# A change to a kernel

A Trainium2 kernel in Tile for eight cores. Each change is traced through the code before it is run; then its result is given, and at the end why.

## The inputs

From the reference program:

~~~python
D_MODEL = 1024
BATCH = 1
SEQ = 256
DEPTH = 2
GRID_W = 64
CTX_LEN = 256
D_FF = 2816
MIX_W = D_MODEL
A_W = MIX_W // 2
B_W = MIX_W - A_W
GMLP_GROUPS = 4
GMLP_CH = A_W // GMLP_GROUPS
GMLP_CHUNK = 128
HGRN_HEADS = 4
HGRN_K = B_W // HGRN_HEADS
HGRN_V = B_W // HGRN_HEADS
HGRN_CHUNK = 64
IN_W = 2 * A_W + 5 * B_W
N_MOD = 9
EPS = 1e-6
POS_THETA = 10000.0
kernel_name = "hybrid_gmlp_hgrn2_diffusion_trunk"
_first_inputs = setup_float32
_narrow_inputs = setup_float32
~~~

The reference program's inputs, by name, type and shape, before any split over the cores:

~~~text
x: bfloat16 [1, 256, 1024]
c: bfloat16 [1, 1024]
ctx: bfloat16 [1, 256, 1024]
c_ctx: bfloat16 [1024]
w_ada: bfloat16 [2, 1024, 9216]
b_ada: bfloat16 [2, 9216]
norm_ffn1_g: bfloat16 [2, 1024]
norm_mix_g: bfloat16 [2, 1024]
norm_ffn2_g: bfloat16 [2, 1024]
ffn1_w1: bfloat16 [2, 1024, 2816]
ffn1_w3: bfloat16 [2, 1024, 2816]
ffn1_w2: bfloat16 [2, 2816, 1024]
ffn2_w1: bfloat16 [2, 1024, 2816]
ffn2_w3: bfloat16 [2, 1024, 2816]
ffn2_w2: bfloat16 [2, 2816, 1024]
w_in: bfloat16 [2, 1024, 3584]
w_out: bfloat16 [2, 1024, 1024]
gmlp_ws: bfloat16 [2, 4, 128, 128]
gmlp_bs: bfloat16 [2, 4, 128]
gmlp_norm_g: bfloat16 [2, 512]
hgrn_lb_fwd: bfloat16 [2, 512]
hgrn_lb_bwd: bfloat16 [2, 512]
hgrn_norm_g: bfloat16 [2, 512]
norm_final_g: bfloat16 [1024]
~~~

## The kernel

This version passes the check below.

~~~python
import numpy as np
import ml_dtypes
import concourse.bass as bass
from concourse import mybir
BF = mybir.dt.bfloat16
F16 = mybir.dt.float16
F32 = mybir.dt.float32
ACT = mybir.ActivationFunctionType
ALU = mybir.AluOpType
GROUPS = [list(range(8))]
ALL = ("core_a", "core_b", "hbm")
QUAD = ("core_a", "core_b")
D = 1024
FF = 352
LEVELS = [64, 32, 16, 8, 4, 2, 1]
CLAMP = -40.0
RP = 258
MP = 130
LAT, CTX = 0, 1
ORDER = """
C.g L.g W.3 C.u0 A.late A.B0 C.u1 C.u2 C.d C.e
L.u0 L.u1 C.s L.u2 C.g C.b0 L.d L.e
C.zt C.zf L.s C.st C.hg L.g C.su L.b0 W.2 C.sc0 L.zt C.sc1 L.zf C.po C.sp L.st A.C0 L.hg L.su C.si W.3 L.sc0 L.sc1 C.wo L.po C.g L.sp W.3 L.si
C.u0 C.u1 L.wo L.g C.u2 A.A1 C.d C.e
L.u0 L.u1 C.s L.u2 A.B1 C.g L.d L.e
C.u0 C.u1 L.s C.u2 L.g C.b1 C.d C.e
L.u0 L.u1 C.s L.u2 C.g L.b1 L.d L.e
C.zt W.3 L.s C.st C.su L.g A.C1 W.6 L.zt L.zf W.6 L.st L.hg L.su W.6 L.sc0 W.3 L.sc1 W.3 L.po L.sp W.2 L.si W.12 L.wo W.4
L.g W.8 L.u0 L.u1 L.u2 L.d L.e W.8 L.s
"""
def input_shard_spec():
    s3 = (None, None, ALL)
    return {
        "x": s3,
        "ctx": s3,
        "norm_ffn1_g": (None, ALL),
        "norm_mix_g": (None, ALL),
        "norm_ffn2_g": (None, ALL),
        "ffn1_w1": s3,
        "ffn1_w3": s3,
        "ffn1_w2": (None, ALL, None),
        "ffn2_w1": s3,
        "ffn2_w3": s3,
        "ffn2_w2": (None, ALL, None),
        "w_out": s3,
        "gmlp_ws": (None, QUAD, None, None),
        "gmlp_bs": (None, QUAD, None),
        "gmlp_norm_g": (None, QUAD),
        "hgrn_lb_fwd": (None, QUAD),
        "hgrn_lb_bwd": (None, QUAD),
        "hgrn_norm_g": (None, QUAD),
        "norm_final_g": (ALL,),
    }
def _tables():
    n = 128
    idx = np.arange(n)
    cf = np.zeros((n, 8, n), np.float16)
    cb = np.zeros((n, 8, n), np.float16)
    mask = np.zeros((n, 2, 512), np.float32)
    for l, m in enumerate(LEVELS):
        for t in range(n):
            a = t // (2 * m) * 2 * m
            mid = a + m
            if t < mid:
                cf[t + 1:mid, l, t] = 1
                cb[t:mid, l, t] = 1
            else:
                cf[mid:t + 1, l, t] = 1
                cb[mid:t, l, t] = 1
        jf = jb = 0
        for b in range(n // (2 * m)):
            a = b * 2 * m
            for o in range(m):
                mask[a:a + m, 0, l * 64 + b * m + o] = 1
                mask[a + m:a + 2 * m, 1, l * 64 + b * m + o] = 1
    for t in range(n):
        cf[:t + 1, 7, t] = 1
        cb[t:, 7, t] = 1
    for j in range(64):
        mask[j, 0, 448 + j] = 1
        mask[64 + j, 1, 448 + j] = 1
    cef = (idx[:, None] > idx[None, :]).astype(np.float16)
    ceb = (idx[:, None] < idx[None, :]).astype(np.float16)
    t16 = np.concatenate([cf.reshape(n, -1), cb.reshape(n, -1), cef, ceb], axis=1)
    tbf = mask.reshape(n, -1).astype(ml_dtypes.bfloat16)
    ident = np.eye(n, dtype=ml_dtypes.bfloat16)
    rows = np.repeat(np.arange(4), 64).astype(np.float32)
    cols = np.tile(np.arange(64), 4).astype(np.float32)
    q = D // 4
    freq = (10000.0 ** (-np.arange(q, dtype=np.float32) / q)).astype(np.float32)
    ar = rows[:, None] * freq[None]
    ac = cols[:, None] * freq[None]
    pos = np.concatenate([np.sin(ar), np.cos(ar), np.sin(ac), np.cos(ac)], axis=-1)
    pos = np.ascontiguousarray(pos.T.astype(np.float32))
    flags = np.zeros((8, 128, 2), np.float32)
    for r in range(8):
        flags[r, :, 0] = r % 2
        flags[r, :, 1] = 1 - r % 2
    return t16, tbf, ident, pos, flags
ISSUE = {}
class K:
    def __init__(self, tc, ins, out):
        self.tc, self.nc, self.ins, self.out = tc, tc.nc, ins, out
        self.last_pe = None
    def t(self, shape, dt, name, bufs=None, tag=None):
        kw = {} if bufs is None else {"bufs": bufs}
        return self.sb.tile(shape, dt, name=name, tag=tag or name, **kw)
    def ps(self, tag, shape=(128, 512), dt=F32):
        return self.pp[tag].tile(list(shape), dt, name=tag, tag=tag)
    def pe(self, inst):
        if self.last_pe is not None:
            self.tc.add_manual_dep(
                inst.ins, self.last_pe,
                mybir.DependencyInfo(mybir.DependencyClass.NoSync, mybir.DependencyReason.DATA),
                reason="PE order")
        self.last_pe = inst.ins.name
        return inst
    def mm(self, *a, **kw):
        return self.pe(self.nc.tensor.matmul(*a, **kw))
    def tr(self, *a, **kw):
        return self.pe(self.nc.tensor.transpose(*a, **kw))
    def sigma(self, out, z, tmp, np_=128, ln_out=None):
        a = self.nc.scalar.activation
        a(tmp, z, ACT.Exp, scale=-1.0)
        ln_out = tmp if ln_out is None else ln_out
        a(ln_out, tmp, ACT.Ln, bias=self.one[:np_])
        a(out, ln_out, ACT.Exp, scale=-1.0)
    def rsqrt(self, out, in_, n, np_=128):
        a = self.nc.scalar.activation
        a(out, in_, ACT.Ln, scale=1.0 / n, bias=self.eps[:np_])
        a(out, out, ACT.Exp, scale=-0.5)
    def exchange(self, name, parts):
        with self.tc.collective(replica_groups=GROUPS, shared_outs=[p[0] for p in parts],
                                sems=len(parts), stream=name) as cc:
            incs = []
            for sem, (dst, src, kind, pat) in zip(cc.sems, parts):
                incs.append(cc.remote_dma_broadcast_einops(dst, src, remote_sem=sem, **{kind: pat}))
            for sem, inc, p in zip(cc.sems, incs, parts):
                cc.wait_inc(sem, inc, acquire=[p[0]])
    def setup(self):
        nc, ins = self.nc, self.ins
        t16, tbf, ident, pos, flags = _tables()
        d_t16 = nc.inline_tensor(t16, name="tab16")
        d_tbf = nc.inline_tensor(tbf, name="tabbf")
        d_id = nc.inline_tensor(ident, name="tabid")
        d_pos = nc.inline_tensor(pos, name="tabpos")
        d_fl = nc.inline_tensor(flags, name="tabflags")
        self.wq = []
        self.wA, self.wB, self.wC, self.w13, self.w2, self.win, self.wo = {}, {}, {}, {}, {}, {}, {}
        rowsA = self.t([32, 128], BF, "rowsA")
        nc.sync.dma_start(rowsA[0:8, :], ins["c"].rearrange("o (k p) -> (o k) p", p=128))
        nc.sync.dma_start(rowsA[8:16, :], ins["c_ctx"].rearrange("(k p) -> k p", p=128))
        xrow = {}
        for s, nm in ((CTX, "ctx"), (LAT, "x")):
            xr = self.t([128, 2, 128], BF, f"xrow{s}")
            nc.sync.dma_start(xr[:], ins[nm].rearrange("o (a p) f -> p (o a) f", p=128))
            xrow[s] = xr
        self.load_w13(0, 1, (0,), nc.scalar)
        self.ident = self.t([128, 128], BF, "ident")
        nc.scalar.dma_start(self.ident[:], d_id[:, :])
        nc.scalar.dma_start(rowsA[16:18, :], ins["norm_ffn1_g"][:, :])
        nc.scalar.preload_act_table_set("natural_log_exp_and_others")
        pid = nc.partition_id()
        self.pid = pid
        self.head = nc.s_assert_within(pid >> 1, 0, 3)
        self.partner = nc.s_assert_within(pid + 1 - (pid & 1) * 2, 0, 7)
        self.one = self.t([128, 1], F32, "one")
        nc.vector.memset(self.one[:], 1.0)
        self.eps = self.t([128, 1], F32, "eps")
        nc.vector.memset(self.eps[:], 1e-6)
        self.ones_bf = self.t([128, 128], BF, "ones_bf")
        nc.vector.memset(self.ones_bf[:], 1.0)
        self.ones_f16 = self.t([128, 1], F16, "ones_f16")
        nc.vector.memset(self.ones_f16[:], 1.0)
        self.load_ada(0, "A")
        nc.scalar.dma_start(rowsA[18:20, :], self.bias_rows(0, "A"))
        post = self.t([128, 256], F32, "post", None, "a")
        nc.sync.dma_start(post[:], d_pos[bass.ds(pid * 128, 128), :])
        self.load_w13(0, 1, (4,))
        rowsB = self.t([32, 128], BF, "rowsB")
        self.bcol = {(0, "A"): (0, 18)}
        r = 0
        for l, part, n in ((0, "B", 3), (0, "C", 4), (1, "A", 2), (1, "B", 3), (1, "C", 4)):
            nc.sync.dma_start(rowsB[r:r + n, :], self.bias_rows(l, part))
            self.bcol[l, part] = (1, r)
            r += n
        self.gpos = {}
        for nm in ("mix", "ffn2", "gmlp", "hgrn"):
            src = ins[f"norm_{nm}_g" if nm in ("mix", "ffn2") else f"{nm}_norm_g"]
            nc.sync.dma_start(rowsB[r:r + 2, :], src[:, :])
            self.gpos[nm] = r
            r += 2
        nc.sync.dma_start(rowsB[r:r + 1, :], ins["norm_final_g"].rearrange("(o f) -> o f", o=1))
        self.gfcol = r
        nb = r + 1
        self.load_ada(0, "B")
        self.load_w2(0, 1)
        fl = self.t([128, 2], F32, "flags")
        nc.sync.dma_start(fl[:], d_fl[bass.ds(pid, 1), :, :].rearrange("o p f -> p (o f)"))
        self.phi, self.nphi = fl[:, 0:1], fl[:, 1:2]
        lbraw = self.t([128, 2, 2, 128], BF, "lbraw")
        for d, nm in enumerate(("hgrn_lb_fwd", "hgrn_lb_bwd")):
            nc.gpsimd.dma_start(lbraw[:, d], ins[nm][:, :].partition_broadcast(128))
        self.bs = self.t([128, 2, 128], BF, "bs")
        nc.gpsimd.dma_start(self.bs[:], ins["gmlp_bs"].rearrange("l o t -> (l o) t").partition_broadcast(128))
        self.load_win(0)
        self.tab16 = self.t([128, 2304], F16, "tab16")
        self.wdma(self.tab16[:], d_t16[:, :])
        self.tabbf = self.t([128, 1024], BF, "tabbf")
        self.wdma(self.tabbf[:], d_tbf[:, :])
        wsr = self.t([128, 2, 128], BF, "wsr")
        nc.sync.dma_start(wsr[:], ins["gmlp_ws"].rearrange("l o t s -> t (l o) s"))
        self.load_ada(0, "C")
        self.load_wo(0)
        self.load_w13(0, 2)
        self.load_w2(0, 2)
        self.load_ada(1, "A")
        self.load_w13(1, 1)
        self.load_ada(1, "B")
        self.load_w2(1, 1)
        self.load_win(1)
        self.load_ada(1, "C")
        self.load_wo(1)
        self.load_w13(1, 2)
        self.load_w2(1, 2)
        self.x = {}
        for s in (LAT, CTX):
            px = self.ps("sm", (128, 1024), BF)
            for a in range(2):
                self.tr(px[:, a * 128:(a + 1) * 128], xrow[s][:, a, :], self.ident[:])
            xt = self.t([128, 256], F32, f"x{s}", 2)
            if s == LAT:
                nc.vector.tensor_tensor(xt[:], px[:, :256], post[:], op=ALU.add)
            else:
                nc.vector.tensor_copy(xt[:], px[:, :256])
            self.x[s] = xt
        self.junk = self.t([128, 512], BF, "junk")
        nc.vector.memset(self.junk[:], 1.0)
        zc = self.t([16, 128], F32, "c_z")
        nc.vector.tensor_scalar(zc[:], rowsA[0:16, :], CLAMP, None, op0=ALU.max)
        tm = self.t([16, 128], F32, "c_t")
        sg = self.t([16, 128], F32, "c_s")
        self.sigma(sg[:], zc[:], tm[:], 16)
        scr = self.t([16, 128], BF, "c_o")
        nc.vector.tensor_tensor(scr[:], rowsA[0:16, :], sg[:], op=ALU.mult)
        pt = self.ps("sm", (128, 512), BF)
        self.tr(pt[:, :16], scr[:], self.ident[0:16, 0:16])
        self.sc = self.t([128, 8, 2], BF, "sc")
        nc.vector.tensor_copy(self.sc[:], pt[:, 0:16].rearrange("p (s k) -> p k s", s=2))
        pt = self.ps("sm", (128, 512), BF)
        self.tr(pt[:, :20], rowsA[0:20, :], self.ident[0:20, 0:20])
        colsA = self.t([128, 20], F32, "colsA")
        nc.vector.tensor_copy(colsA[:], pt[:, :20])
        self.mods = {}
        self.bcols = {0: colsA}
        self.do_ada(0, "A")
        self.mb = {}
        self.lateargs = (rowsB, nb, lbraw, wsr)
    def late_setup(self):
        nc = self.nc
        rowsB, nb, lbraw, wsr = self.lateargs
        pt = self.ps("sm", (128, 512), BF)
        self.tr(pt[:, :nb], rowsB[0:nb, :], self.ident[0:nb, 0:nb])
        colsB = self.t([128, 32], F32, "colsB")
        nc.vector.tensor_copy(colsB[:, :nb], pt[:, :nb])
        self.bcols[1] = colsB
        self.half8 = self.t([8, 2, 128], BF, "half8")
        for h, f in enumerate((self.nphi, self.phi)):
            nc.vector.tensor_scalar(self.half8[:, h], self.ones_bf[0:8, :], f[0:8], None, op0=ALU.mult)
        z = self.t([128, 2, 128], F32, "lb_z", None, "zf")
        nc.vector.tensor_tensor(z[:], lbraw[:, :, 1, :], lbraw[:, :, 0, :], op=ALU.subtract)
        nc.vector.tensor_scalar(z[:], z[:], CLAMP, None, op0=ALU.max)
        tm2 = self.t([128, 2, 128], F32, "lb_t", None, "lt")
        self.lb = self.t([128, 2, 128], F32, "lb")
        self.sigma(self.lb[:], z[:], tm2[:])
        self.omlb = self.t([128, 2, 128], F32, "omlb")
        nc.vector.tensor_scalar(self.omlb[:], self.lb[:], -1.0, 1.0, op0=ALU.mult, op1=ALU.add)
        self.wsT = self.t([128, 2, 128], BF, "wsT")
        for l in range(2):
            p = self.ps("sm", (128, 1024), BF)
            self.tr(p[:, :128], wsr[:, l, :], self.ident[:])
            nc.vector.tensor_copy(self.wsT[:, l, :], p[:, :128])
    def wdma(self, out, in_):
        ins = self.nc.sync.dma_start(out, in_).ins
        if len(self.wq) >= 3:
            self.tc.add_manual_dep(
                ins, self.wq[-3].name,
                mybir.DependencyInfo(mybir.DependencyClass.Sync, mybir.DependencyReason.DATA),
                reason="weight loads in turn")
        self.wq.append(ins)
    def bias_rows(self, l, part):
        b, pid = self.ins["b_ada"], self.pid
        if part == "A":
            return b[l].rearrange("(j f) -> j f", f=1024)[0:2, bass.ds(pid * 128, 128)]
        n, base = {"B": (384, 2048), "C": (512, 5120)}[part]
        return b[l, bass.ds(pid * n + base, n)].rearrange("(j p) -> j p", p=128)
    def gcol(self, which, l):
        if which == "ffn1":
            return self.bcols[0][:, 16 + l:17 + l]
        c = self.gpos[which] + l
        return self.bcols[1][:, c:c + 1]
    def load_ada(self, l, part):
        src, pid = self.ins["w_ada"][l], self.pid
        if part == "A":
            w = self.t([128, 8, 256], BF, "wA")
            for j in (1, 0):
                self.wdma(w[:, :, j * 128:(j + 1) * 128],
                          src[:, bass.ds(pid * 128 + j * 1024, 128)].rearrange("(k p) c -> p k c", p=128))
            self.wA[l] = w
            return
        n, base = {"B": (384, 2048), "C": (512, 5120)}[part]
        w = self.t([128, 8, n], BF, f"w{part}")
        for k in range(0, 8, 4):
            self.wdma(w[:, k:k + 4],
                      src[k * 128:(k + 4) * 128, bass.ds(pid * n + base, n)].rearrange("(k p) c -> p k c", p=128))
        (self.wB if part == "B" else self.wC)[l] = w
    def load_w13(self, l, f, ks=(0, 4), eng=None):
        if 0 in ks:
            self.w13[l, f] = self.t([128, 8, 2 * FF], BF, f"w13_{f}")
        w = self.w13[l, f]
        for k in ks:
            for h, nm in enumerate((f"ffn{f}_w1", f"ffn{f}_w3")):
                dst = w[:, k:k + 4, h * FF:(h + 1) * FF]
                src = self.ins[nm][l, k * 128:(k + 4) * 128, :].rearrange("(k p) c -> p k c", p=128)
                if eng is None:
                    self.wdma(dst, src)
                else:
                    eng.dma_start(dst, src)
    def load_w2(self, l, f):
        w2 = self.t([128, 3, 1024], BF, f"w2_{f}")
        src = self.ins[f"ffn{f}_w2"]
        self.wdma(w2[:, 0:2, :], src[l, 0:256, :].rearrange("(k p) c -> p k c", p=128))
        self.wdma(w2[:96, 2, :], src[l, 256:352, :])
        self.w2[l, f] = w2
    def load_win(self, l):
        w = self.t([128, 8, 896], BF, "win")
        for j, blk in enumerate((3, 4, 5, 1, 0, 2, 6)):
            self.wdma(
                w[:, :, j * 128:(j + 1) * 128],
                self.ins["w_in"][l, :, bass.ds(self.head * 128 + blk * 512, 128)].rearrange(
                    "(k p) c -> p k c", p=128))
        self.win[l] = w
    def load_wo(self, l):
        w = self.t([128, 8, 128], BF, "wo")
        self.wdma(w[:], self.ins["w_out"][l].rearrange("(k p) c -> p k c", p=128))
        self.wo[l] = w
    def do_ada(self, l, part):
        nc = self.nc
        w, n = {"A": (self.wA, 2), "B": (self.wB, 3), "C": (self.wC, 4)}[part]
        w = w[l]
        bi, off = self.bcol[l, part]
        p = self.ps("sm")
        for j in range(n):
            for k in range(8):
                self.mm(p[:, 2 * j:2 * j + 2], w[:, k, j * 128:(j + 1) * 128], self.sc[:, k, :],
                                 start=(k == 0), stop=(k == 7))
        m = self.t([128, n, 2], F32, f"msend{part}{l}")
        nc.vector.tensor_tensor(m[:], p[:, :2 * n].rearrange("p (j s) -> p j s", s=2),
                                self.bcols[bi][:, off:off + n].unsqueeze(2).broadcast_to([128, n, 2]), op=ALU.add)
        if part == "A":
            self.mods[l, part] = (None, m)
            return
        g = self.t([128, 8 * n, 2], F32, f"mods{part}{l}")
        self.exchange("mods", [(g[:].rearrange("p (r j) s -> p r (j s)", r=8), m[:].rearrange("p j s -> p (j s)"),
                                "repeat", "R p f -> S p R f")])
        own = self.t([128, n, 2], F32, f"own{part}{l}")
        nc.vector.tensor_copy(
            own[:], g[:].rearrange("p (m k) s -> p m k s", k=8)[:, :, bass.ds(self.pid, 1), :].rearrange(
                "p m o s -> p (m o) s"))
        self.mods[l, part] = (g, own)
    def mod_part(self, l, j):
        part, base = ("A", 0) if j < 2 else (("B", 2) if j < 5 else ("C", 5))
        return self.mods[l, part], j - base
    def mod_own(self, l, j, s):
        (g, own), jj = self.mod_part(l, j)
        return own[:, jj, s:s + 1]
    def mod_all(self, l, j, s):
        (g, own), jj = self.mod_part(l, j)
        return g[:, jj * 8:(jj + 1) * 8, s:s + 1]
    def sq_row(self, s):
        nc = self.nc
        sq = self.t([128, 256], BF, "sq")
        nc.scalar.activation(sq[:], self.x[s][:], ACT.Square)
        p = self.ps("sm")
        self.mm(p[0:1, :256], self.ones_bf[:, 0:1], sq[:], start=True, stop=True)
        row = self.t([1, 2, 256], BF, f"row{s}")
        nc.vector.tensor_copy(row[:, 0], p[0:1, :256])
        nc.vector.tensor_tensor(row[:, 1], p[0:1, :256], row[:, 0], op=ALU.subtract)
        return row
    def gscale(self, l, site, s):
        nc = self.nc
        gs = self.t([128, 1], F32, f"gs{s}", 2)
        j = {"ffn1": 1, "mix": 4, "ffn2": 7}[site]
        nc.vector.scalar_tensor_tensor(gs[:], self.mod_own(l, j, s), 1.0, self.gcol(site, l), op0=ALU.add, op1=ALU.mult)
        return gs
    def gather_ffn(self, l, site, s):
        nc = self.nc
        shift = {"ffn1": 0, "ffn2": 6}[site]
        xs = self.t([128, 257], BF, f"xs{s}")
        with self.tc.high_priority():
            gs = self.gscale(l, site, s)
            nc.vector.tensor_copy(xs[:, 256:257], self.mod_own(l, shift, s))
            nc.vector.tensor_scalar(xs[:, 0:256], self.x[s][:], gs[:], None, op0=ALU.mult)
            row = self.sq_row(s)
            rv = self.t([128, 8, RP], BF, f"xg{s}")
            rows = self.t([8, 2, 256], BF, f"rows{s}")
            self.exchange(f"s{s}", [
                (rv[:, :, 0:257], xs[:], "repeat", "R p f -> S p R f"),
                (rows[:].rearrange("p a f -> p (a f)"), row[:].rearrange("p a f -> p (a f)"), "repeat", "R p f -> S (R p) f"),
            ])
        return rv, rows
    def ffn(self, l, f, s):
        nc = self.nc
        site = f"ffn{f}"
        rv, rows = self.gather_ffn(l, site, s)
        yield "g"
        w, w2 = self.w13[l, f], self.w2[l, f]
        hid = self.t([128, 3, 256], BF, f"hid{s}")
        for j in range(3):
            m = 128 if j < 2 else 96
            pa = []
            for h in range(2):
                p = self.ps("mm")
                for k in range(8):
                    c0 = h * FF + j * 128
                    self.mm(p[:m, :257], w[:, k, c0:c0 + m], rv[:, k, 0:257], start=(k == 0), stop=(k == 7))
                pa.append(p)
            p1, p3 = pa
            if j == 0:
                with self.tc.high_priority():
                    pr = self.ps("sm")
                    for a in range(2):
                        self.mm(pr[:, :256], self.ones_bf[0:8, :], rows[:, a], start=(a == 0), stop=(a == 1))
                    r = self.t([128, 256], F32, f"rbc{s}")
                    self.rsqrt(r[:], pr[:, :256], D)
            y1 = self.t([128, 256], BF, "y1_", 3)
            nc.vector.tensor_tensor(y1[:m], p1[:m, :256], r[:m], op=ALU.mult)
            zc = self.t([128, 256], BF, "zc_", 3)
            nc.vector.tensor_scalar(zc[:m], y1[:m], p1[:m, 256:257], CLAMP, op0=ALU.add, op1=ALU.max)
            tm = self.t([128, 256], F32, "tm_", 3)
            sg = self.t([128, 256], BF, "sg_", 3)
            self.sigma(sg[:m], zc[:m], tm[:m], m)
            y3 = self.t([128, 256], BF, "y3_", 3)
            nc.vector.tensor_tensor(y3[:m], p3[:m, :256], r[:m], op=ALU.mult)
            w3 = self.t([128, 256], BF, "w3_", 3)
            nc.vector.scalar_tensor_tensor(w3[:m], y3[:m], p3[:m, 256:257], zc[:m], op0=ALU.add, op1=ALU.mult)
            nc.vector.tensor_tensor(hid[:m, j, :], w3[:m], sg[:m], op=ALU.mult)
            yield f"u{j}"
        snd = self.t([128, 8, 256], BF, f"asend{s}")
        pd = [self.ps("mm") for o in range(4)]
        def down(o, i, js):
            c0 = (2 * o + i) * 128
            for j in js:
                m = 128 if j < 2 else 96
                self.mm(pd[o][:, i * 256:(i + 1) * 256], w2[:m, j, c0:c0 + 128], hid[:m, j, :],
                        start=(j == 0), stop=(j == 2))
        for o in range(4):
            down(o, 0, (0, 1))
        for o in range(4):
            down(o, 0, (2,))
            down(o, 1, (0, 1, 2))
            dst = snd[:, 2 * o:2 * o + 2, :].rearrange("p a b -> p (a b)")
            if o % 2 == 0:
                nc.scalar.copy(dst, pd[o][:])
            else:
                nc.vector.tensor_copy(dst, pd[o][:])
            if o == 1:
                yield "d"
        rcv = self.t([128, 8, 256], BF, f"arecv{s}", 2, f"rcv{s}")
        self.exchange(f"s{s}", [(rcv[:], snd[:], "rearrange", "R p S f -> S p R f")])
        yield "e"
        gate = {1: 2, 2: 8}[f]
        with self.tc.high_priority():
            gh = self.t([128, 1], F32, f"gh{s}", 2)
            nc.vector.tensor_scalar(gh[:], self.mod_own(l, gate, s), 0.5, None, op0=ALU.mult)
            p = self.ps("mm")
            for k in range(8):
                self.mm(p[:, :256], self.ident[:], rcv[:, k, :], start=(k == 0), stop=(k == 7))
            self.update(s, p[:, :256], gh[:])
        yield "s"
    def update(self, s, psum, col):
        xn = self.t([128, 256], F32, f"x{s}", 2)
        self.nc.vector.scalar_tensor_tensor(xn[:], psum, col, self.x[s][:], op0=ALU.mult, op1=ALU.add)
        self.x[s] = xn
    def mixer_bias(self, l, s):
        nc = self.nc
        sh = self.t([128, 8, 1], BF, f"shb{s}")
        nc.vector.tensor_copy(sh[:], self.mod_all(l, 3, s))
        p = self.ps("mm")
        for k in range(8):
            self.mm(p[:], sh[:, k, :].broadcast_to([128, 128]), self.win[l][:, k, 0:512], start=(k == 0), stop=(k == 7))
        b = self.t([128, 512], F32, f"mbias{s}")
        nc.scalar.copy(b[:], p[:])
        self.mb[l, s] = b
    def mixer(self, l, s, full):
        nc = self.nc
        xs = self.t([128, 4, 256], BF, "xsm", 2)
        rv = self.t([128, 8, MP], BF, f"xm{s}")
        rows = self.t([8, 2, 256], BF, f"rows{s}")
        with self.tc.high_priority():
            gs = self.gscale(l, "mix", s)
            nc.vector.tensor_scalar(xs[:], self.x[s][:].unsqueeze(1).broadcast_to([128, 4, 256]), gs[:], None,
                                    op0=ALU.mult)
            row = self.sq_row(s)
            nc.vector.tensor_copy(rv[:, :, 128:129], self.mod_all(l, 3, s))
            self.exchange(f"s{s}", [
                (rv[:, :, 0:128], xs[:].rearrange("p d (h t) -> p (d h) t", h=2), "rearrange", "R p S f -> S p R f"),
                (rows[:].rearrange("p a f -> p (a f)"), row[:].rearrange("p a f -> p (a f)"), "repeat", "R p f -> S (R p) f"),
            ])
        yield "g"
        mb = self.mb[l, s]
        with self.tc.high_priority():
            p = self.ps("sm")
            ha = [(h, a) for h in range(2) for a in range(2)]
            for n_, (h, a) in enumerate(ha):
                self.mm(p[:, 0:128], self.half8[:, h], rows[:, a, h * 128:(h + 1) * 128], start=(n_ == 0), stop=(n_ == 3))
            for n_, (h, a) in enumerate(ha):
                self.mm(p[:, 128:129], rows[:, a, h * 128:(h + 1) * 128], self.half8[:, h, 0:1], start=(n_ == 0),
                        stop=(n_ == 3))
            rr = self.t([128, 129], F32, f"rm{s}")
            self.rsqrt(rr[:], p[:, 0:129], D)
            rbc, rcol = rr[:, 0:128], rr[:, 128:129]
            w = self.win[l]
            n = 512 if full else 384
            pt = self.ps("mm")
            for k in range(8):
                self.mm(pt[:, :n], rv[:, k, 0:128], w[:, k, 0:n], start=(k == 0), stop=(k == 7))
            zf = self.t([128, 256], F32, "zf")
            nc.vector.scalar_tensor_tensor(zf[:], pt[:, 0:256], rcol, mb[:, 0:256], op0=ALU.mult, op1=ALU.add)
            nc.vector.tensor_scalar(zf[:], zf[:], CLAMP, None, op0=ALU.max)
            v = self.t([128, 128], BF, f"v{s}")
            nc.vector.scalar_tensor_tensor(v[:], pt[:, 256:384], rcol, mb[:, 256:384], op0=ALU.mult, op1=ALU.add)
            if full:
                y = self.t([128, 4, 128], BF, f"y{s}")
                nc.vector.scalar_tensor_tensor(y[:, 0], pt[:, 384:512], rcol, mb[:, 384:512], op0=ALU.mult, op1=ALU.add)
            lt = self.t([128, 256], F32, "lt")
            gate = self.t([128, 256], F32, "gate")
            gl = self.t([128, 256], F16, f"gl{s}")
            if l == 0:
                self.sigma(gate[:], zf[:], lt[:], ln_out=gl[:])
                gsign = -1.0
            else:
                self.sigma(gate[:], zf[:], lt[:])
                nc.vector.tensor_tensor(gate[:], gate[:], self.omlb[:].rearrange("p d k -> p (d k)"), op=ALU.mult)
                nc.vector.tensor_tensor(gate[:], gate[:], self.lb[:].rearrange("p d k -> p (d k)"), op=ALU.add)
                nc.scalar.activation(gl[:], gate[:], ACT.Ln)
                gsign = 1.0
            kt = self.t([128, 256], BF, f"kt{s}")
            nc.vector.tensor_scalar(kt[:], gate[:], -1.0, 1.0, op0=ALU.mult, op1=ALU.add)
        yield "zt"
        if full:
            pz = self.ps("mm")
            for j in range(3):
                for k in range(8):
                    self.mm(pz[:, j * 129:(j + 1) * 129], w[:, k, 512 + j * 128:640 + j * 128], rv[:, k, 0:129],
                                     start=(k == 0), stop=(k == 7))
            pzv = pz[:, :387].rearrange("p (j t) -> p j t", t=129)
            nc.vector.tensor_tensor(y[:, 1:4], pzv[:, :, 0:128], rbc.unsqueeze(1).broadcast_to([128, 3, 128]), op=ALU.mult)
            for j in (1, 2, 0):
                nc.vector.tensor_scalar(y[:, j + 1], y[:, j + 1], pzv[:, j, 128:129], None, op0=ALU.add)
            a = self.t([128, 4, 128], F32, "a")
            c0 = 1.5957691216057308
            c1 = 0.044715 * c0
            tm = self.t([128, 4, 128], F32, "atm")
            sg = self.t([128, 4, 128], BF, "asg")
            nc.vector.tensor_scalar(a[:, 2:4], y[:, 2:4], CLAMP, None, op0=ALU.max)
            nc.scalar.activation(tm[:, 2:4], a[:, 2:4], ACT.Exp, scale=-1.0)
            nc.vector.tensor_tensor(a[:, 0:2], y[:, 0:2], y[:, 0:2], op=ALU.mult)
            nc.vector.scalar_tensor_tensor(a[:, 0:2], a[:, 0:2], c0 / c1, y[:, 0:2], op0=ALU.add, op1=ALU.mult)
            nc.vector.tensor_scalar(a[:, 0:2], a[:, 0:2], CLAMP / c1, None, op0=ALU.max)
            nc.scalar.activation(tm[:, 0:2], a[:, 0:2], ACT.Exp, scale=-c1)
            nc.scalar.activation(tm[:], tm[:], ACT.Ln, bias=self.one[:])
            nc.scalar.activation(sg[:], tm[:], ACT.Exp, scale=-1.0)
            g = self.t([128, 4, 128], BF, f"g{s}")
            nc.vector.tensor_tensor(g[:], y[:], sg[:], op=ALU.mult)
            yield "zf"
        with self.tc.high_priority():
            pe = self.ps("sm")
            tail = self.tab16[:, 2048:2304]
            for d in range(2):
                self.mm(pe[:, d * 128:(d + 1) * 128], tail[:, d * 128:(d + 1) * 128], gl[:, d * 128:(d + 1) * 128],
                                 start=True, stop=True)
                self.mm(pe[:, 256 + d:257 + d], gl[:, d * 128:(d + 1) * 128], self.ones_f16[:], start=True, stop=True)
            usnd = self.t([128, 258], BF, f"usnd{s}")
            ee = self.t([128, 256], BF, "ee")
            nc.scalar.activation(ee[:], pe[:, 0:256], ACT.Exp, scale=gsign)
            dd = self.t([128, 2], F32, f"dd{s}")
            nc.scalar.activation(dd[:], pe[:, 256:258], ACT.Exp, scale=gsign)
            nc.vector.tensor_copy(usnd[:, 256:258], dd[:])
            nc.vector.tensor_tensor(ee[:], ee[:], kt[:], op=ALU.mult)
        yield "st"
        if full:
            kT, Es = self.decays(s, gl, kt, gsign)
            yield "hg"
        with self.tc.high_priority():
            pu = self.ps("sm")
            for d in range(2):
                self.mm(pu[:, d * 128:(d + 1) * 128], ee[:, d * 128:(d + 1) * 128], v[:], start=True, stop=True)
            uown = self.t([128, 256], F32, f"uown{s}")
            nc.vector.tensor_copy(usnd[:, 0:256], pu[:, 0:256])
            nc.scalar.copy(uown[:], pu[:, 0:256])
            ug = self.t([128, 8, 258], BF, f"ug{s}", 2, f"rcv{s}")
            self.exchange(f"s{s}", [(ug[:], usnd[:], "repeat", "R p f -> S p R f")])
            par = self.t([128, 258], F32, f"par{s}")
            nc.vector.tensor_copy(par[:], ug[:, bass.ds(self.partner, 1), :].rearrange("p o f -> p (o f)"))
        z = dict(rv=rv, rbc=rbc, rcol=rcol, pt=pt, mb=mb, v=v, gl=gl, kt=kt, gsign=gsign, uown=uown, par=par, dd=dd)
        if full:
            z.update(g=g, kT=kT, Es=Es)
        if s == CTX:
            self.s0 = self.ctx_state(z)
        yield "su"
        if full:
            yield from self.mixer_rest(l, s, z)
    def decays(self, s, gl, kt, gsign):
        nc = self.nc
        pk = self.ps("sm", (128, 1024), BF)
        for d in range(2):
            self.tr(pk[:, d * 128:(d + 1) * 128], kt[:, d * 128:(d + 1) * 128], self.ident[:])
        kT = self.t([128, 3, 128], BF, f"kT{s}")
        nc.vector.tensor_copy(kT[:, 0:2].rearrange("p a b -> p (a b)"), pk[:, 0:256])
        nc.vector.tensor_tensor(kT[:, 2], kT[:, 0], kT[:, 1], op=ALU.add)
        Es = []
        for d in range(2):
            E = self.t([128, 8, 128], BF, "E", 2)
            for h in range(2):
                pd = self.ps("mm")
                self.mm(pd[:], gl[:, d * 128:(d + 1) * 128],
                        self.tab16[:, d * 1024 + h * 512:d * 1024 + (h + 1) * 512], start=True, stop=True)
                nc.scalar.activation(E[:, 4 * h:4 * h + 4].rearrange("p a b -> p (a b)"), pd[:], ACT.Exp,
                                     scale=gsign)
            Es.append(E)
        return kT, Es
    def ctx_state(self, z):
        nc = self.nc
        par, uown, dd = z["par"], z["uown"], z["dd"]
        co = self.t([128, 4], F32, "ctxco")
        out = []
        for d in range(2):
            first = (self.nphi, self.phi)[d]
            other = (self.phi, self.nphi)[d]
            nc.vector.scalar_tensor_tensor(co[:, 2 * d:2 * d + 1], par[:, 256 + d:257 + d], first, other,
                                           op0=ALU.mult, op1=ALU.add)
            nc.vector.scalar_tensor_tensor(co[:, 2 * d + 1:2 * d + 2], dd[:, d:d + 1], other, first,
                                           op0=ALU.mult, op1=ALU.add)
            st = self.t([128, 128], F32, f"sctx{d}")
            nc.vector.tensor_scalar(st[:], uown[:, d * 128:(d + 1) * 128], co[:, 2 * d:2 * d + 1], None, op0=ALU.mult)
            nc.vector.scalar_tensor_tensor(st[:], par[:, d * 128:(d + 1) * 128], co[:, 2 * d + 1:2 * d + 2], st[:],
                                           op0=ALU.mult, op1=ALU.add)
            out.append(st)
        return out
    def state_in(self, s, z, s0):
        nc = self.nc
        par = z["par"]
        res = []
        for d in range(2):
            first = (self.nphi, self.phi)[d]
            other = (self.phi, self.nphi)[d]
            si = self.t([128, 128], BF, f"sin{s}{d}")
            if s0 is None:
                nc.vector.tensor_scalar(si[:], par[:, d * 128:(d + 1) * 128], other, None, op0=ALU.mult)
            else:
                c = self.t([128, 1], F32, f"sinc{d}")
                nc.vector.scalar_tensor_tensor(c[:], par[:, 256 + d:257 + d], other, first, op0=ALU.mult, op1=ALU.add)
                tmp = self.t([128, 128], F32, f"sint{d}")
                nc.vector.tensor_scalar(tmp[:], par[:, d * 128:(d + 1) * 128], other, None, op0=ALU.mult)
                nc.vector.scalar_tensor_tensor(si[:], s0[d][:], c[:], tmp[:], op0=ALU.mult, op1=ALU.add)
            res.append(si)
        return res
    def mixer_rest(self, l, s, z):
        nc = self.nc
        g = z["g"]
        vg, uT, qT, ogT = g[:, 0], g[:, 1], g[:, 2], g[:, 3]
        kT, Es = z["kT"], z["Es"]
        Q = []
        AA = self.t([128, 2, 512], BF, "AA", 2)
        for d in range(2):
            E = Es[d]
            kk = self.t([128, 7, 128], BF, "KK", 2)
            nc.vector.tensor_tensor(kk[:], E[:, 0:7], kT[:, d:d + 1].broadcast_to([128, 7, 128]), op=ALU.mult)
            qq = self.t([128, 8, 128], BF, "QQ", 4)
            nc.vector.tensor_tensor(qq[:], E[:], qT.unsqueeze(1).broadcast_to([128, 8, 128]), op=ALU.mult)
            psc = self.ps("mm")
            for i, m in enumerate(LEVELS):
                rhs = qq[:, i].rearrange("p (b h m) -> p b h m", h=2, m=m)[:, :, 1 - d, :]
                self.mm(psc[:, i * 64:(i + 1) * 64].rearrange("p (b m) -> p b m", m=m), kk[:, i], rhs,
                        start=True, stop=True)
            self.mm(psc[:, 448:512], kT[:, 2], qT[:, d * 64:(d + 1) * 64], start=True, stop=True)
            nc.vector.tensor_tensor(AA[:, d], psc[:], self.tabbf[:, d * 512:(d + 1) * 512], op=ALU.mult)
            Q.append(qq)
            yield f"sc{d}"
        po = self.ps("mm")
        v = z["v"]
        self.mm(po[:, 0:128].rearrange("p (d t) -> p d t", d=2), v[:], AA[:, :, 448:512], start=True, stop=False,
                         skip_group_check=True)
        for d in range(2):
            for i, m in enumerate(LEVELS):
                o = po[:, 0:128].rearrange("p (b h m) -> p b h m", h=2, m=m)[:, :, 1 - d, :]
                self.mm(o, v[:], AA[:, d, i * 64:(i + 1) * 64].rearrange("p (b m) -> p b m", m=m),
                                 start=False, stop=False, skip_group_check=True)
        yield "po"
        ms = self.t([128, 2, 128], BF, f"ms{s}")
        vsq = self.t([128, 128], F32, "vsq")
        vss = self.t([128, 1], F32, "vss")
        nc.scalar.activation(vsq[:], vg, ACT.Square, accum_out=vss[:])
        vrs = self.t([128, 1], F32, "vrs")
        self.rsqrt(vrs[:], vss[:], 128)
        vn = self.t([128, 128], BF, "vn")
        nc.vector.tensor_scalar(vn[:], vg, vrs[:], None, op0=ALU.mult)
        pg = self.ps("sm")
        self.mm(pg[:, 0:128], vn[:], self.wsT[:, l, :], start=True, stop=True)
        sv = self.t([128, 128], BF, "sv")
        nc.vector.scalar_tensor_tensor(sv[:], pg[:, 0:128], self.gcol("gmlp", l), self.bs[:, l, :], op0=ALU.mult, op1=ALU.add)
        nc.vector.tensor_tensor(ms[:, 0], sv[:], uT, op=ALU.mult)
        yield "sp"
        sin = self.state_in(s, z, None if s == CTX else self.s0)
        for d in range(2):
            self.mm(po[:, 0:128], sin[d][:], Q[d][:, 7, :], start=False, stop=(d == 1), skip_group_check=True)
        osq = self.t([128, 128], BF, "osq")
        nc.scalar.activation(osq[:], po[:, 0:128], ACT.Square)
        pn = self.ps("sm")
        self.mm(pn[:, 0:128], self.ones_bf[:], osq[:], start=True, stop=True)
        ors = self.t([128, 128], F32, "ors")
        self.rsqrt(ors[:], pn[:, 0:128], 128)
        ob = self.t([128, 128], F32, "ob")
        nc.vector.scalar_tensor_tensor(ob[:], po[:, 0:128], self.gcol("hgrn", l), ogT, op0=ALU.mult, op1=ALU.mult)
        nc.vector.tensor_tensor(ms[:, 1], ob[:], ors[:], op=ALU.mult)
        mr = self.t([128, 8, 2, 128], BF, f"mr{s}", 2, f"rcv{s}")
        self.exchange(f"s{s}", [(mr[:].rearrange("p r a t -> p r (a t)"), ms[:].rearrange("p a t -> p (a t)"), "repeat",
                                 "R p f -> S p R f")])
        yield "si"
        wo = self.wo[l]
        p = self.ps("mm")
        for i in range(8):
            a, h = i // 4, i % 4
            self.mm(p[:, :256].rearrange("p (r t) -> p r t", r=2), wo[:, i, :], mr[:, 2 * h:2 * h + 2, a, :],
                             start=(i == 0), stop=(i == 7))
        with self.tc.high_priority():
            self.update(s, p[:, :256], self.mod_own(l, 5, s))
        yield "wo"
    def warm(self, n):
        for _ in range(n):
            self.mm(self.wbank[:], self.ones_bf[:], self.junk[:], start=True, stop=True)
    def final(self):
        nc = self.nc
        x = self.x[LAT]
        xb = self.t([128, 256], BF, "xfin")
        nc.vector.tensor_scalar(xb[:], x[:], self.bcols[1][:, self.gfcol:self.gfcol + 1], None, op0=ALU.mult)
        sq = self.t([128, 256], BF, "sq")
        nc.scalar.activation(sq[:], x[:], ACT.Square)
        p = self.ps("sm", (128, 1024), BF)
        for a in range(2):
            self.tr(p[:, a * 128:(a + 1) * 128], xb[:, a * 128:(a + 1) * 128], self.ident[:])
        pq = self.ps("sm")
        for a in range(2):
            self.mm(pq[:, a:a + 1], sq[:, a * 128:(a + 1) * 128], self.ones_bf[:, 0:1], start=True, stop=True)
        xt = self.t([128, 130], F32, "xfinT")
        nc.vector.tensor_copy(xt[:, 0:128].bitcast(BF), p[:, :256])
        nc.scalar.copy(xt[:, 128:130], pq[:, 0:2])
        fr = self.t([128, 8, 130], F32, "fr", 2, "rcv0")
        self.exchange("s0", [(fr[:], xt[:], "repeat", "R p f -> S p R f")])
        ss = self.t([128, 2], F32, "fss")
        nc.vector.tensor_reduce(ss[:], fr[:, :, 128:130].rearrange("p r a -> p a r"),
                                axis=mybir.AxisListType.X, op=ALU.add)
        rs = self.t([128, 2], F32, "frs")
        self.rsqrt(rs[:], ss[:], D)
        for a in range(2):
            o = self.t([128, 8, 128], BF, "fo", 2, "E")
            nc.vector.tensor_scalar(o[:], fr[:, :, a * 64:(a + 1) * 64].bitcast(BF), rs[:, a:a + 1], None, op0=ALU.mult)
            (nc.sync if a == 0 else nc.scalar).dma_start(self.out[0, a * 128:(a + 1) * 128, :],
                                                         o[:].rearrange("p r f -> p (r f)"))
    def stream(self, s):
        for l in range(2):
            yield from self.ffn(l, 1, s)
            yield from self.mixer(l, s, s == LAT or l == 0)
            if s == LAT or l == 0:
                yield from self.ffn(l, 2, s)
    def run(self):
        tc = self.tc
        with tc.sbuf_pool(name="sb", bufs=1) as sb, tc.psum_pool(name="pmm", bufs=5) as pmm, \
                tc.psum_pool(name="psm", bufs=2) as psm, tc.psum_pool(name="pwm", bufs=1) as pwm:
            self.sb = sb
            self.pp = {"mm": pmm, "sm": psm}
            self.wbank = pwm.tile([128, 512], F32, name="wbank", tag="wbank")
            self.setup()
            gen = {"C": self.stream(CTX), "L": self.stream(LAT)}
            for word in ORDER.split():
                who, step = word.split(".")
                if who == "W":
                    self.warm(int(step))
                elif word == "A.late":
                    self.late_setup()
                elif step[0] == "b":
                    self.mixer_bias(int(step[1]), {"C": CTX, "L": LAT}[who])
                elif who == "A":
                    self.do_ada(int(step[1]), step[0])
                else:
                    got = next(gen[who])
                    assert got == step, (word, got)
            for g in gen.values():
                assert next(g, None) is None
            self.final()
            self.issue_order()
    def issue_order(self):
        block = self.nc.cur_bb.bb.instructions
        for engine, order in ISSUE.items():
            ours = [i for i in block if str(i.engine).split(".")[-1] == engine and movable(i)]
            if len(order) != len(ours):
                continue
            for a, b in zip(order, order[1:]):
                self.tc.add_manual_dep(
                    ours[b], ours[a].name,
                    mybir.DependencyInfo(mybir.DependencyClass.NoSync, mybir.DependencyReason.DATA),
                    reason="issue order")
def movable(inst):
    return type(inst).__name__ in ("InstActivation", "InstTensorScalarPtr", "InstTensorTensor", "InstTensorCopy",
                                   "InstTensorReduce", "InstRemoteDMABroadcastHostgenTriggerAnt")
def kernel(tc, ins, outs):
    K(tc, ins, outs[0]).run()
~~~

## The check

Each version is built for the chip and then run in the instruction-level simulator with its race detector on. The run must end, and the outputs must be finite and agree with the reference within bounds. A version can fail by a data race, a semaphore race, a deadlock, NaN or inf, wrong values, a read of memory that it has not written, or a refusal by the build. The simulator fills memory that was never written with NaN and refuses most reads of bytes that still belong to an earlier tile. Tile gives a tile its slot at its first write; tiles of one tag take their slots in the order in which the code first writes them, while other ready work may be reordered; a deadlock over slots is found when the kernel is built.

## Change 1, to the kernel above

~~~diff
--- before.py
+++ after.py
@@ -18,8 +18,8 @@
 MP = 130
 LAT, CTX = 0, 1
 ORDER = """
-C.g L.g W.3 C.u0 A.late A.B0 C.u1 C.u2 C.d C.e
-L.u0 L.u1 C.s L.u2 C.g C.b0 L.d L.e
+C.g L.g W.3 C.u0 A.late C.u1 A.B0 C.u2 C.d C.e
+L.u0 L.u1 C.s L.u2 C.g C.b0 L.d L.e A.late2
 C.zt C.zf L.s C.st C.hg L.g C.su L.b0 W.2 C.sc0 L.zt C.sc1 L.zf C.po C.sp L.st A.C0 L.hg L.su C.si W.3 L.sc0 L.sc1 C.wo L.po C.g L.sp W.3 L.si
 C.u0 C.u1 L.wo L.g C.u2 A.A1 C.d C.e
 L.u0 L.u1 C.s L.u2 A.B1 C.g L.d L.e
@@ -178,26 +178,26 @@
         nc.sync.dma_start(post[:], d_pos[bass.ds(pid * 128, 128), :])
         self.load_w13(0, 1, (4,))
         rowsB = self.t([32, 128], BF, "rowsB")
-        self.bcol = {(0, "A"): (0, 18)}
-        r = 0
-        for l, part, n in ((0, "B", 3), (0, "C", 4), (1, "A", 2), (1, "B", 3), (1, "C", 4)):
-            nc.sync.dma_start(rowsB[r:r + n, :], self.bias_rows(l, part))
+        self.bcol = {(0, "A"): (0, 18), (1, "A"): (1, 14)}
+        for l, part, n, r in ((0, "B", 3, 0), (0, "C", 4, 3), (1, "B", 3, 7), (1, "C", 4, 10)):
+            (nc.gpsimd if l else nc.scalar).dma_start(rowsB[r:r + n, :], self.bias_rows(l, part))
             self.bcol[l, part] = (1, r)
-            r += n
+        nc.scalar.dma_start(rowsB[14:16, :], self.bias_rows(1, "A"))
         self.gpos = {}
+        r = 16
         for nm in ("mix", "ffn2", "gmlp", "hgrn"):
             src = ins[f"norm_{nm}_g" if nm in ("mix", "ffn2") else f"{nm}_norm_g"]
-            nc.sync.dma_start(rowsB[r:r + 2, :], src[:, :])
+            nc.gpsimd.dma_start(rowsB[r:r + 2, :], src[:, :])
             self.gpos[nm] = r
             r += 2
-        nc.sync.dma_start(rowsB[r:r + 1, :], ins["norm_final_g"].rearrange("(o f) -> o f", o=1))
+        nc.gpsimd.dma_start(rowsB[r:r + 1, :], ins["norm_final_g"].rearrange("(o f) -> o f", o=1))
         self.gfcol = r
         nb = r + 1
+        fl = self.t([128, 2], F32, "flags")
+        nc.scalar.dma_start(fl[:], d_fl[bass.ds(pid, 1), :, :].rearrange("o p f -> p (o f)"))
+        self.phi, self.nphi = fl[:, 0:1], fl[:, 1:2]
         self.load_ada(0, "B")
         self.load_w2(0, 1)
-        fl = self.t([128, 2], F32, "flags")
-        nc.sync.dma_start(fl[:], d_fl[bass.ds(pid, 1), :, :].rearrange("o p f -> p (o f)"))
-        self.phi, self.nphi = fl[:, 0:1], fl[:, 1:2]
         lbraw = self.t([128, 2, 2, 128], BF, "lbraw")
         for d, nm in enumerate(("hgrn_lb_fwd", "hgrn_lb_bwd")):
             nc.gpsimd.dma_start(lbraw[:, d], ins[nm][:, :].partition_broadcast(128))
@@ -267,6 +267,9 @@
         self.half8 = self.t([8, 2, 128], BF, "half8")
         for h, f in enumerate((self.nphi, self.phi)):
             nc.vector.tensor_scalar(self.half8[:, h], self.ones_bf[0:8, :], f[0:8], None, op0=ALU.mult)
+    def late_setup2(self):
+        nc = self.nc
+        rowsB, nb, lbraw, wsr = self.lateargs
         z = self.t([128, 2, 128], F32, "lb_z", None, "zf")
         nc.vector.tensor_tensor(z[:], lbraw[:, :, 1, :], lbraw[:, :, 0, :], op=ALU.subtract)
         nc.vector.tensor_scalar(z[:], z[:], CLAMP, None, op0=ALU.max)
@@ -789,6 +792,8 @@
                     self.warm(int(step))
                 elif word == "A.late":
                     self.late_setup()
+                elif word == "A.late2":
+                    self.late_setup2()
                 elif step[0] == "b":
                     self.mixer_bias(int(step[1]), {"C": CTX, "L": LAT}[who])
                 elif who == "A":
~~~

### Trace

1. The diff, hunk by hunk.
 - `ORDER`: `A.B0` moves from before `C.u1` to after it, and `A.late2` is added after `L.e` on the second line. This touches PSUM tag `sm`, stream `mods` and the PE chain.
 - `rowsB` loads: bias rows move to `nc.scalar` or `nc.gpsimd`, and gain rows to `nc.gpsimd`. Row numbers are now literals, and `bcol[1, "A"]` is set by hand.
 - `flags`: the same load, now earlier and on `nc.scalar`.
 - `late_setup` is split: `lb`, `omlb` and `wsT` go to `late_setup2`, with tags `zf`, `lt`, `sm`.
 - `run`: a branch for `A.late2`.

2. Row layout of `rowsB`. The old loop placed (0,B) at 0..2, (0,C) at 3..6, (1,A) at 7..8, (1,B) at 9..11 and (1,C) at 12..15. The new literals give (0,B) 0..2, (0,C) 3..6, (1,B) 7..9, (1,C) 10..13. The separate load `rowsB[14:16, :]` takes `bias_rows(1, "A")`, two rows, and `bcol[1, "A"]` is `(1, 14)`. Then `r = 16`: mix 16..17, ffn2 18..19, gmlp 20..21, hgrn 22..23, final 24. `nb` is 25, as in the old code (16 + 8 + 1).
 Every row 0..24 has one writer, with no overlap and no gap. `late_setup` transposes `rowsB[0:nb]` into 25 columns of `colsB`, which has 32. `do_ada` takes `off:off + n`: for (1,A) 14:16, for (1,B) 7:10, for (1,C) 10:14. All agree.

3. Does the loop variable `r` leak into the gains? The tuple loop leaves `r` at 10, but `r = 16` is assigned before the gain loop. `gcol` reads `self.gpos[which] + l`, from 16 up. Closed by `r = 16`.

4. Are the new issuing engines legal? The loads are plain BF to BF copies, DRAM to SBUF, with no transpose or cast. The Trainium skill's page "DMA: Bandwidth & Descriptors" ties transpose to the SP and ACT queues and cast and accumulate to GpSimd; a plain copy fits any of the three.
 The new point is a run-time offset on GpSimd: `bias_rows(1, "B")` slices with `bass.ds(pid * 384 + 2048, 384)`. For pid 7 the slice is 4736..5119. For part C it is `pid * 512 + 5120`, and pid 7 ends at 9215, below 9 * 1024 = 9216. All are in bounds.
 `pid` comes from `nc.partition_id()` and already feeds sync DMAs, a scalar DMA (`bias_rows(0, "A")`) and a vector access pattern in `own`. The lines that realise it per engine are not printed, and no GpSimd DMA with `ds(pid)` existed before. The Trainium skill does not say whether anything bars it; a register offset is an ordinary software-generated descriptor input, so this stays a small residual risk rather than a fault.

5. Is `rowsB` complete before it is read? Nine DMAs on two queues write disjoint rows, and queue order alone does not prove that they have all landed. The transpose `self.tr(pt[:, :nb], rowsB[0:nb, :], ...)` reads them all, and Tile tracks each write by access history, so that read waits on each DMA's completion. The writers come earlier in `setup()` than the reader in `late_setup`. The DMAs need no value from PE or DVE, so no cycle passes through them.

6. `flags`. The tile is `[128, 2]` F32 and the source F32, issued on ACT with `ds(pid, 1)`. `self.phi` and `self.nphi` are assigned in `setup` before `late_setup` builds `half8`. The tag `flags` has one tile. Nothing is left unwritten.

7. `A.B0` after `C.u1`. `do_ada(0, "B")` reads `self.bcols[1]`, set by `A.late`, which stands earlier on the line. It produces mods 2, 3 and 4. The first readers are `C.s` on line 2 (`gate` 2), the mixer `C.g` (`gscale` index 4 and `mod_all(l, 3, s)`) and `C.b0`. All come after line 1, so no `KeyError` arises.
 Could the mods exchange deadlock against stream `s1`? Its inputs are `wB`, `sc` and `colsB`, none of which comes from an exchange still to be issued. All eight cores run the same program.

8. PSUM slots. Tag `sm` has 2 buffers. The sequence is now `C.u0` `pr`, late `pt`, B0 `p`, then `L.u0` `pr`, the `sq_row` bank of mixer `C.g`, and the two transposes in late2.
 Each bank is released by DVE or ACT: `pr` by `rsqrt`, `pt` by the `colsB` copy, B0 by the `m` add, `sq_row` by the two row operations, late2 by the `wsT` copies. None of those readers needs a later PE instruction. `C.u1` itself takes only `mm` banks, released by `y1`, `zc`, `y3` and `w3`. The PE chain follows code order, so no later PE instruction stands ahead of one that frees its bank.

9. Tags `zf` and `lt`, one buffer each. `lb_z` and `lb_t` now first appear in late2, after `L.e`. Had the mixer already written `zf` by then? Line 2's `C.g` runs the mixer only to `yield "g"`, before `zf`. `C.zt` opens line 3. So `lb_z` remains the first tile of its tag, and mixer `zf` waits for its release.
 Can `high_priority` in `C.zt` put the waiting work ahead of the release? First writes of one tag keep code order. The release needs only the final read of `lb_z` by the first `Exp` in `sigma`, and `lb_t` ends at that chain's last `Exp`. Their input, `lbraw`, is a DMA with no dependency. There is no cycle.

10. Readers of what late2 makes. Outside `late_setup2`, `self.lb` and `self.omlb` are read only in the `else` of `if l == 0`, the layer 1 mixers. `wsT` is read in `mixer_rest` between `po` and `sp`, first at `C.sp` on line 3. `half8` is read at `C.zt`, and it stayed in `late_setup`. `late_setup2` unpacks `self.lateargs`, which `setup` stores, so `wsr` and `lbraw` have names.

11. Does a weight queue close a loop? `wsr` is loaded on sync ahead of `load_ada(0, "C")`; the first load that reuses a weight slot is `load_ada(1, "A")`, later in the list, waiting on the release of `wA` by `do_ada(0, "A")`. `load_ada(1, "B")` waits on `A.B0`, whose operands were loaded earlier. The PE transposes of `wsr` wait on nothing behind them.

12. Dispatch. `"A.late2".split(".")` gives who `A`, step `late2`. The test `word == "A.late"` is exact equality, so it does not capture `A.late2`; the new `elif` does, before `do_ada(int(step[1]), ...)` could try `int("a")`. The generator words are in the same order for C and L, so `assert got == step` holds. `ISSUE` is empty, so no recorded order disagrees.

13. Values. All arithmetic is unchanged, and only time and queue move. The `sigma` call in late2 uses `Exp` and `Ln` under the preloaded set. No space grows, since tags and sizes are the same.

14. Weighing. No certain fault was found. The riskiest new access is the GpSimd load of `rowsB` rows 7..13 with a `pid` offset; its bytes are closed by the tracked read in `self.tr(pt[:, :nb], rowsB[0:nb, :], ...)`, and its indices by the literals matching `bcol`. What remains is a possible build refusal over that offset on GpSimd, or an unforeseen slot ordering. The forecast is a pass.

Verdict before the run: it passes the check (chance of passing: 90 in 100).

### Result

The version passed the check.

## Why change 1 passed

A near version read memory that it had not written, or went out of bounds:

~~~text
concourse.bass_interp.WorkerFailure: Worker process crashed during simulation: 1 (exit code 1), 2 (exit code 1), 3 (exit code 1), 4 (exit code 1), 5 (exit code 1), 6 (exit code 1), 7 (exit code 1), 8 (exit code 1)
Worker 1 raised ValueError: rowsB_174: access pattern [[384, 2], [1, 384]] at element offset 0, with 2-byte elements, spans bytes [0, 768) of each partition, counted from the tensor's first byte there, but the tensor's bytes there are [0, 256). On trn2 a run past the end does not wrap into the next partition: it lands on whatever is allocated after the tensor in the same one. Keep the access inside the tensor, or allocate one tensor that covers the whole range
[cut]
~~~

From that version to this one:

~~~diff
--- before.py
+++ after.py
@@ -180,10 +180,7 @@
         rowsB = self.t([32, 128], BF, "rowsB")
         self.bcol = {(0, "A"): (0, 18), (1, "A"): (1, 14)}
-        for part, n, r in (("B", 3, 0), ("C", 4, 6)):
-            base = {"B": 2048, "C": 5120}[part]
-            nc.scalar.dma_start(rowsB[r:r + 2 * n, :].rearrange("(l j) p -> l j p", l=2),
-                                ins["b_ada"][:, bass.ds(pid * n * 128 + base, n * 128)].rearrange("l (j p) -> l j p", p=128))
-            self.bcol[0, part] = (1, r)
-            self.bcol[1, part] = (1, r + n)
+        for l, part, n, r in ((0, "B", 3, 0), (0, "C", 4, 3), (1, "B", 3, 7), (1, "C", 4, 10)):
+            (nc.gpsimd if l else nc.scalar).dma_start(rowsB[r:r + n, :], self.bias_rows(l, part))
+            self.bcol[l, part] = (1, r)
         nc.scalar.dma_start(rowsB[14:16, :], self.bias_rows(1, "A"))
         self.gpos = {}
~~~

The place most easily broken was the SBUF side of the bias loads. Each load in the passing version writes a plain slice of rows, such as `rowsB[r:r + n, :]` or `rowsB[14:16, :]`: partitions in dim 0, one 256-byte row per partition, nothing stepping partitions later. The literals 0, 3, 7, 10, 14 and 16 onward fill rows 0 to 24 once each and match `bcol` and `gpos`, so the transpose of `rowsB[0:nb, :]` with `nb` 25 reads only written rows, ordered by Tile's tracking.

The near version merged both layers of a part (B, then C) into one DMA per part with `rowsB[r:r + 2 * n, :].rearrange("(l j) p -> l j p", l=2)`. There dim 0 is `l`, stepping three rows (384 elements) for part B, and `j` becomes a later step of one row. The message prints the collapsed pattern `[[384, 2], [1, 384]]`: 384 contiguous 2-byte elements, 768 bytes in a partition whose tensor holds 256. The message says that a run past the end does not wrap into the next partition. The rule behind it stands in the Trainium skill's DMA page: a DMA takes the partition from dim 0 only, and later steps run on inside that partition. Splitting by layer in `for l, part, n, r in (...)` removes that pattern.

The trace in hindsight. The forecast was right. Steps 2 and 5 decided the layout and ordering, but step 4 asked only about queue legality and DRAM bounds and never named the dim-0 form of the SBUF destination, which is the risk the near version shows. False words: step 5, "Nine DMAs on two queues"; the printed code issues ten, four from the loop, one for `rowsB[14:16, :]`, four gains and one final gain. Its conclusion stands. Step 13's "only time and queue move" is also too narrow: the layer 1 bias rows change place in `rowsB` as well, which step 2 had already matched against `bcol`. Step 4's doubt about a `pid` offset on GpSimd rested on lines not printed; the pass settles it for the build and the simulator, a chip was not run. The pass also settles the slot-order doubt of step 14 for this build.

To carry over. When several small loads into an SBUF tile are merged or split, write out the SBUF-side pattern and check that partitions appear only in dim 0 and that later dims stay within the tensor's bytes per partition.
